# A change to a kernel

A Trainium2 kernel in raw Bass. Each change is traced through the code before it is run; then its result is given, and at the end why.

## The inputs

From the reference program:

~~~python
D_MODEL = 1024
BATCH = 1
SEQ = 1024
DEPTH = 2
DEC_BATCH = 8
DEC_SEQ = 8
PAST_LEN = 256
PAGE_SIZE = 128
N_A_LAYERS = DEPTH // 2
N_B_LAYERS = DEPTH - N_A_LAYERS
D_FF = 4 * D_MODEL
EPS = 1e-6
A_HEADS = 8
A_DK = D_MODEL // A_HEADS
A_DV = D_MODEL // A_HEADS
A_QK_W = A_HEADS * A_DK
A_V_W = A_HEADS * A_DV
A_CONV = 4
A_CHUNK = 64
A_CONV_W = 2 * A_QK_W + A_V_W
A_IN_W = A_CONV_W + A_V_W + 2 * A_HEADS
B_HEADS = 8
B_HD = D_MODEL // (2 * B_HEADS)
B_QK_W = B_HEADS * 2 * B_HD
B_V_W = B_HEADS * 2 * B_HD
ROPE_THETA = 500000.0
ROT_DIM = B_HD // 4
Q_BLOCK = 128
kernel_name = "yoco_gdn_diffattn_step"
~~~

The reference program's inputs, by name, type and shape:

~~~text
x_prompt: float32 [1, 1024, 1024]
x_sample: float32 [8, 8, 1024]
cache_k: float32 [20, 128, 8, 2, 64]
cache_v: float32 [20, 128, 8, 128]
page_table: int32 [8, 2]
state_delta: float32 [1, 8, 8, 128, 128]
state_conv: float32 [1, 8, 3, 3072]
ln_mix: float32 [2, 1024]
ln_mlp: float32 [2, 1024]
w_up: float32 [2, 1024, 4096]
w_down: float32 [2, 4096, 1024]
w_in_a: float32 [1, 1024, 4112]
conv_a: float32 [1, 4, 3072]
a_log: float32 [1, 8]
dt_bias: float32 [1, 8]
o_norm_a: float32 [1, 128]
w_out_a: float32 [1, 1024, 1024]
ln_kv: float32 [1024]
w_kv: float32 [1024, 2048]
k_norm: float32 [64]
w_q_b: float32 [1, 1024, 1024]
q_norm_b: float32 [1, 64]
lam_q1: float32 [1, 64]
lam_k1: float32 [1, 64]
lam_q2: float32 [1, 64]
lam_k2: float32 [1, 64]
subln_b: float32 [1, 128]
w_out_b: float32 [1, 1024, 1024]
~~~

## The kernel

This version passes the check below. Parts that the changes do not touch are left out, as marked.

~~~python
import math
import numpy as np
import concourse.bass as bass
from concourse import mybir
F32 = mybir.dt.float32
F32R = mybir.dt.float32r
BF16 = mybir.dt.bfloat16
I32 = mybir.dt.int32
ALU = mybir.AluOpType
ACT = mybir.ActivationFunctionType
AX = mybir.AxisListType
ds = bass.ds
P = 128
D = 1024
KC = D // P
# ... lines 16 to 20 left out
TP = 3 * GRP
WIDTH = [GRP, GRP, T - 2 * GRP]
H = 8
DH = D // H
FF = 4 * D
EPS = 1e-6
TAPS = 4
CONVW = 3 * D
U = SEQ // P + 1
# ... lines 30 to 55 left out
def rope_tables():
# ... lines 57 to 60 left out
    for m in range(2):
        for half in range(2):
            r = slice(m * B_HD + half * ROT // 2, m * B_HD + (half + 1) * ROT // 2)
            cos[r], sin[r] = np.cos(ang), np.sin(ang) * (2 * half - 1)
# ... lines 65 to 67 left out
        self.sem, self.per = nc.alloc_semaphore(name), per
    def at(self, i, k=None):
        v = i * self.per + (self.per if k is None else k)
        return max(v, 0) if isinstance(v, int) else v
class Slab:
    def __init__(self, n0, per=0, j=0):
# ... lines 74 to 76 left out
        self.half = n0 // 2 + (per // 2) * j
# ... lines 78 to 80 left out
def program(nc, x_prompt, x_sample, cache_k, cache_v, page_table, state_delta, state_conv,
            ln_mix, ln_mlp, w_up, w_down, w_in_a, conv_a, a_log, dt_bias, o_norm_a, w_out_a,
            ln_kv, w_kv, k_norm, w_q_b, q_norm_b, lam_q1, lam_k1, lam_q2, lam_k2, subln_b, w_out_b,
            y_prompt, y_sample, k_prompt, v_prompt, k_sample, v_sample,
# ... lines 85 to 87 left out
    class Region:
        def __init__(self, at):
            self.at = at
        def tensor(self, name, shape, dt=F32):
            size = int(np.prod(shape[1:])) * (2 if dt == BF16 else 4)
            t = nc.alloc_sbuf_tensor_at(name, shape, dt, offset=base + self.at)
            self.at += (size + 31) // 32 * 32
            assert self.at <= top, (name, self.at, top)
            return t
    mem = Region(0)
# ... lines 98 to 101 left out
    RAW = [mem.tensor(f"w_raw{s}", [P, KC, P]) for s in range(2)]
# ... lines 103 to 105 left out
    IDENT = mem.tensor("ident", [P, P])
# ... lines 107 to 111 left out
    work_at = mem.at
# ... lines 113 to 115 left out
    PS = nc.alloc_psum_tensor("ps", [P, 8, 512], F32)
# ... lines 117 to 121 left out
    def load_slab(sp, s, src, wide=False):
        dst = RAW[s.slot][:, :, :]
        if wide:
            dst = dst.rearrange("p (k a) c -> p k (a c)", a=2)
        sp.wait_ge(w_lo.sem, w_lo.at(s.n - 2))
        sp.dma_start(dst, src).then_inc(w_dma[s.slot], 16)
    def scale_slab(pool, s, g):
        pool.wait_ge(w_dma[s.slot], 16 * s.half + 16)
# ... lines 130 to 134 left out
    def hi_slab(act, s):
        act.wait_ge(w_scaled.sem, w_scaled.at(s.n))
        act.wait_ge(w_used.sem, w_used.at(s.n - 2))
        nc.scalar.activation(WH[s.slot][:, :, :], RAW[s.slot][:, :, :], ACT.Copy).then_inc(w_hi.sem, 1)
# ... lines 139 to 142 left out
    def slab_products(s, bank, xh, xl, ks, chunks, cols=None, first=True, last=True):
        for k in ks:
            for t, (w, x) in enumerate(((WH, xh), (WH, xl), (WL, xh))):
                wt = w[s.slot][:, k, :] if cols is None else \
                    w[s.slot][:, :, :].rearrange("p (k a) c -> p k (a c)", a=2)[:, k, cols]
                for g in range(3):
                    mm = nc.tensor.matmul(PS[:, bank + g, 0:WIDTH[g]], wt, x[:, k, g * GRP:g * GRP + WIDTH[g]],
                                          start=(k == 0 and t == 0), stop=(k == chunks - 1 and t == 2))
        return mm
# ... lines 152 to 157 left out
    mem = Region(work_at)
    XIN = [mem.tensor(f"x_in{i}", [P, D]) for i in range(4)]
# ... lines 160 to 167 left out
    SQ0 = mem.tensor("sq_token", [P, D])
    keep = Region(top - 12288)
# ... lines 170 to 185 left out
    t_tr = Steps(nc, "xy_transposed")
    t_hi = Steps(nc, "x_hi_and_y_copied_by_scalar")
    t_lo = Steps(nc, "x_lo_and_y_copied_by_vector")
# ... lines 189 to 198 left out
    def tile_width(t):
        return P if t < SEQ // P else NS
    def start_sync(sp):
        def const(dst, a, name):
            sp.dma_start(dst, nc.inline_tensor(np.ascontiguousarray(a), name).ap()).then_inc(c_in, 16)
        const(IDENT[:, :], np.eye(P, dtype=np.float32), "c_ident")
        xs = x_sample.rearrange("b q d -> (b q) d")
        for t in range(U):
            if t == 4:
# ... lines 208 to 213 left out
                for m in range(2):
                    c = slice(m * B_HD, (m + 1) * B_HD)
# ... lines 216 to 224 left out
            if t >= 4:
                sp.wait_ge(t_tr.sem, t_tr.at(t - 4))
                sp.wait_ge(t_ss.sem, t_ss.at(t - 4))
            w = tile_width(t)
            src = x_prompt[0, t * P:(t + 1) * P, :] if t < U - 1 else xs
            sp.dma_start(XIN[t % 4][0:w, :], src).then_inc(x_in[t % 4], 16)
    def start_tensor(pe):
        pe.wait_ge(c_in, 16 * N_CONST)
        for t in range(U):
            w = tile_width(t)
            pe.wait_ge(x_in[t % 4], 16 * (t // 4 + 1))
            pe.wait_ge(t_lo.sem, t_lo.at(t - 2))
            b = 4 + 2 * (t % 2)
            for k in range(KC):
                mm = nc.tensor.transpose(PS[:, b + k // 4, (k % 4) * P:(k % 4) * P + w],
                                         XIN[t % 4][0:w, k * P:(k + 1) * P], IDENT[0:w, 0:w])
            mm.then_inc(t_tr.sem, 1)
# ... lines 242 to 245 left out
        nc.tensor.transpose(PS[:, 3, 0:44], PROWS[:, :], IDENT[0:44, 0:44]).then_inc(s_tr.sem, 1)
        pe.wait_ge(s_cp.sem, s_cp.at(0))
        nc.tensor.transpose(PS[:, 3, 0:96], CROWS[:, :], IDENT[0:96, 0:96]).then_inc(s_tr.sem, 1)
# ... lines 249 to 251 left out
        pe.wait_ge(t_lo.sem, t_lo.at(U - 1))
        for r in range(24):
            mm = nc.tensor.transpose(PS[:, 4 + r // 12, (r % 12) * 24:(r % 12) * 24 + 24],
                                     SROWS[:, r * P:(r + 1) * P], IDENT[0:24, 0:24])
        mm.then_inc(s_tr.sem, 1)
    def sum_bcast(pe, t):
        pe.wait_ge(t_dg.sem, t_dg.at(t))
        w = tile_width(t)
# ... lines 260 to 263 left out
    def start_scalar(act):
        exp_ln_set()
        for t in range(U):
            w = tile_width(t)
# ... lines 268 to 273 left out
            act.wait_ge(t_tr.sem, t_tr.at(t))
            b = 4 + 2 * (t % 2)
            for half in range(2):
                ins = nc.scalar.activation(XH[:, 4 * half:4 * half + 4, t * P:t * P + w],
                                           PS[:, b + half, :].rearrange("p (k c) -> p k c", k=4)[:, :, 0:w], ACT.Copy)
            ins.then_inc(t_hi.sem, 1)
        act.wait_ge(s_tr.sem, s_tr.at(0))
        nc.scalar.activation(PAR[:, :], PS[:, 3, 0:44], ACT.Copy).then_inc(s_cp.sem, 1)
        act.wait_ge(s_tr.sem, s_tr.at(1))
        nc.scalar.activation(CW[:, :, :, :].rearrange("p a b c -> p (a b c)"), PS[:, 3, 0:96], ACT.Copy).then_inc(s_cp.sem, 1)
# ... lines 284 to 286 left out
        nc.scalar.activation(LAM[:, :], PS[:, 3, 0:2], ACT.Copy).then_inc(s_cp.sem, 1)
        act.wait_ge(s_tr.sem, s_tr.at(2))
        nc.scalar.activation(SCT[:, :, :, :, :].rearrange("p s h b w -> p (s h b w)").rearrange("p (k c) -> p k c", k=2),
                             PS[:, 4:6, 0:288], ACT.Copy).then_inc(s_cp.sem, 1)
    def start_vector(dve):
# ... lines 292 to 298 left out
        for t in range(U):
            w = tile_width(t)
            dve.wait_ge(t_ss.sem, t_ss.at(t))
            dve.wait_ge(t_bc.sem, t_bc.at(t - 2))
            nc.vector.tensor_scalar(DIAG[t % 2][0:w, 0:w], IDENT[0:w, 0:w], SSC[0:w, t:t + 1], None,
                                    ALU.mult).then_inc(t_dg.sem, 1)
            dve.wait_ge(t_hi.sem, t_hi.at(t))
            b = 4 + 2 * (t % 2)
            for half in range(2):
                c = (slice(None), slice(4 * half, 4 * half + 4), slice(t * P, t * P + w))
                ins = nc.vector.tensor_tensor(XL[c], PS[:, b + half, :].rearrange("p (k c) -> p k c", k=4)[:, :, 0:w],
                                              XH[c].bitcast(F32), ALU.subtract)
            ins.then_inc(t_lo.sem, 1)
# ... lines 312 to 320 left out
    mem = Region(work_at)
    RP = [mem.tensor(f"conv_in_prompt{i}", [P, TAPS - 1 + SEQ]) for i in range(2)]
    RS = [mem.tensor(f"conv_in_sample{i}", [P, NB, TAPS - 1 + NQ]) for i in range(2)]
    QKV = [mem.tensor(f"{n}_t", [P, UW]) for n in "qkv"]
# ... lines 325 to 337 left out
    mem.at = a_y + UW * 4
# ... lines 339 to 349 left out
    SB8 = Region(a_lt).tensor("state_sample", [P, NB, P])
    SQ = Region(a_at).tensor("squares", [P, TP])
    WT = Region(a_t).tensor("w_t", [P, U, P])
    DT = Region(a_u).tensor("decay_t", [P, UW])
    DB = Region(a_y).tensor("decay_beta_t", [P, UW])
    UZ = Region(a_y).tensor("u_by_batch", [NS, NB, P])
    RN = Region(a_k).tensor("head_rstd", [P, TP])
    mem = Region(a_lt)
# ... lines 358 to 373 left out
    def gates_sync(sp):
        sp.wait_ge(t_dg.sem, t_dg.at(U - 1))
        sp.wait_ge(s_cp.sem, s_cp.at(3))
        end = 4 * D + 2 * H
# ... lines 378 to 390 left out
    def gates_tensor(pe):
        pe.wait_ge(g_dve.sem, g_dve.at(0))
        pe.wait_ge(t_lo.sem, t_lo.at(U - 1))
# ... lines 394 to 402 left out
        for u in range(U):
            w = tile_width(u)
            mm = nc.tensor.transpose(PS[0:w, u // 3, (u % 3) * P:(u % 3 + 1) * P], BAF[:, u * P:u * P + w],
                                     IDENT[:, :])
# ... lines 407 to 417 left out
    def gates_scalar(act):
        act.wait_ge(g_pool.sem, g_pool.at(0))
        nc.scalar.activation(WBH[:, :, :], WBR[:, :, :], ACT.Copy).then_inc(g_act.sem, 1)
        act.wait_ge(t_bc.sem, t_bc.at(U - 1))
        nc.scalar.activation(RSTD[:, 0:SEQ].rearrange("p (a c) -> p a c", a=2), PS[:, 0:2, :], ACT.Ln,
                             scale=1.0 / D, bias=EPS).then_inc(n_ln.sem, 1)
        nc.scalar.activation(RSTD[:, SEQ:T], PS[:, 2, 0:NS], ACT.Ln, scale=1.0 / D, bias=EPS).then_inc(n_ln.sem, 1)
# ... lines 425 to 537 left out
    def cols(u, n=1):
        return slice(u * P, (u + n) * P)
# ... lines 540 to 543 left out
    def b3(bank, n=3):
        return PS[:, bank, 0:n * P].rearrange("p (u c) -> p u c", u=n)
    def in_slab(g, s):
        return Slab(4 * g + s) if isinstance(g, int) else Slab(4 + s, 4, g - 1)
    def half_rows(v):
        return slice(v * HB, (v + 1) * HB)
    def hcols(x, n=1):
        return slice(x * HB, (x + n) * HB)
# ... lines 552 to 557 left out
    def delta_sync(sp, h, g):
        if g is not None:
            for s in range(3):
                load_slab(sp, in_slab(g, s), w_in_a[0, :, ds(s * D + g * P, P)].rearrange("(k p) c -> p k c", p=P))
# ... lines 562 to 566 left out
        if g is not None:
            load_slab(sp, in_slab(g, 3), w_in_a[0, :, ds(3 * D + g * P, P)].rearrange("(k p) c -> p k c", p=P))
# ... lines 569 to 589 left out
    def delta_pre_tensor(pe, h):
        pe.wait_ge(d_hs.sem, d_hs.at(h))
        for G in range(NG):
            pe.wait_ge(a_ev.sem, a_ev.at(4 * h + 3, G + 1 + G // 2))
            for x in range(3):
                u = 3 * G + x
                mm = nc.tensor.matmul(PS[:, G, cols(x)], HS[:, 2, u:u + 1].to_broadcast([P, P]), IDENT[:, :],
# ... lines 597 to 599 left out
        for G in range(NG):
            if G == 2:
                pe.wait_ge(d_lt.sem, d_lt.at(h, 1))
            for other, bank in ((1, KK_BANK[G]), (0, QK_BANK[G])):
                for x in range(3):
                    c = cols(3 * G + x)
                    mm = nc.tensor.matmul(PS[:, bank, cols(x)], QKV[1][:, c], QKV[other][:, c], start=True, stop=True)
            mm.then_inc(d_kk.sem, 1)
        pe.wait_ge(a_si.sem, a_si.at(4 * h + 2))
        for G in range(NG):
            pe.wait_ge(d_ec.sem, d_ec.at(h, G + 1))
            pe.wait_ge(d_lt.sem, d_lt.at(h, G + 2))
            for x in range(3):
                u = 3 * G + x
                nc.tensor.transpose(PS[:, G, cols(x)], QKV[1][:, cols(u)], IDENT[:, :])
                mm = nc.tensor.transpose(PS[:, VT_BANK[G], cols(x)], QKV[2][:, cols(u)], IDENT[:, :])
# ... lines 616 to 630 left out
    def delta_levels_tensor(pe, h):
        def half(r):
# ... lines 633 to 675 left out
        for r in range(NR):
            half(r)
# ... lines 678 to 680 left out
        for G in range(NG):
# ... lines 682 to 684 left out
            for x in range(3):
                u = 3 * G + x
                mm = nc.tensor.matmul(PS[:, G, cols(x)], KB[:, u, :], UI[:, u, :], start=True, stop=True)
# ... lines 688 to 699 left out
    def scan_o(pe, h, t):
# ... lines 701 to 705 left out
        if t > 0:
            nc.tensor.matmul(PS[:, 4, 0:P], ST[t % 2][:, :], QD[:, cols(t)], start=True, stop=False)
        nc.tensor.matmul(PS[:, 4, 0:P], UU[t % 2][:, :], ATT[:, t, :], start=(t == 0), stop=True).then_inc(d_po.sem, 1)
        nc.tensor.matmul(PS[:, 5, 0:P], KD[:, t, :], UU[t % 2][:, :], start=True, stop=True).then_inc(d_ps.sem, 1)
    def scan_sample_u(pe, h):
        pe.wait_ge(d_uc.sem, d_uc.at(h, U - 1))
        pe.wait_ge(d_si, 16 * h + 16)
        last = U - 1
        nc.tensor.matmul(PS[:, 3, NS:P], VB[:, last, :], UI[:, last, NS:P], start=True, stop=True)
        for b in range(NB):
            nc.tensor.matmul(PS[:, 3, b * NQ:(b + 1) * NQ], SB8[:, b, :], WT[:, last, b * NQ:(b + 1) * NQ],
                             start=(b == 0), stop=False, skip_group_check=True)
        mm = nc.tensor.matmul(PS[:, 3, 0:NS], VB[:, last, :], UI[:, last, 0:NS], start=False, stop=True,
                              skip_group_check=True)
        mm.then_inc(d_pu.sem, 1)
    def scan_sample_o(pe, h):
        last = U - 1
        pe.wait_ge(d_uc.sem, d_uc.at(h, U))
        pe.wait_ge(d_oc.sem, d_oc.at(h, U - 1))
        nc.tensor.transpose(PS[:, 4, 0:P], U8T[:, :], IDENT[:, :]).then_inc(d_pu.sem, 1)
        for b in range(NB):
            nc.tensor.matmul(PS[:, 3, b * NQ:(b + 1) * NQ], SB8[:, b, :],
                             QD[:, last * P + b * NQ:last * P + (b + 1) * NQ],
                             start=(b == 0), stop=False, skip_group_check=True)
        pe.wait_ge(d_uc.sem, d_uc.at(h))
        mm = nc.tensor.matmul(PS[:, 3, 0:NS], U8[:, :], ATT[0:NS, last, 0:NS], start=False, stop=True,
                              skip_group_check=True)
        mm.then_inc(d_po.sem, 1)
    def scan_sample_state(pe, h):
        last = U - 1
        pe.wait_ge(d_uz.sem, d_uz.at(h))
        pe.wait_ge(d_st.sem, d_st.at(h, U - 1))
        for half in range(2):
            mm = nc.tensor.matmul(PS[:, 5 - half, :], KD[0:NS, last, :], UZ[:, 4 * half:4 * half + 4, :],
# ... lines 740 to 747 left out
    def delta_window_tensor(pe, h, g):
        for s in range(4):
# ... lines 750 to 757 left out
            for k in range(KC):
# ... lines 759 to 782 left out
                elif g is not None:
                    mm = slab_products(n, 0, XH, XL, [k], KC)
            if g is not None:
                mm.then_inc(w_used.sem, 1)
    def tail_tensor(pe, h, g):
# ... lines 788 to 792 left out
        for s in range(3):
            mm = nc.tensor.transpose(PS[0:27, 7, cols(s)], TAIL[:, s, :], IDENT[:, :])
        mm.then_inc(a_tp.sem, 1)
    def act_norm(act, sq, pe_s, ln, i, src, scale):
        nc.scalar.activation(SQ[:, :], src, ACT.Square).then_inc(sq.sem, 1)
# ... lines 798 to 812 left out
    def delta_main_scalar(act, h, slab):
        act.wait_ge(d_pu.sem, d_pu.at(h, 0))
        for G in range(NG):
            act.wait_ge(d_df.sem, d_df.at(h, G + 1))
            for x in range(3):
                u = 3 * G + x
                ins = nc.scalar.activation(DB[:, cols(u)], DT[:, cols(u)], ACT.Exp, bias=HS[:, 0, u:u + 1])
            ins.then_inc(d_ex.sem, 1)
            c = slice(G * GW, (G + 1) * GW)
# ... lines 822 to 826 left out
        for G in range(NG):
# ... lines 828 to 830 left out
            nc.scalar.activation(g3(VB, G), b3(VT_BANK[G]), ACT.Copy)
            act.wait_ge(d_sc.sem, d_sc.at(h, G + 1))
            for x in range(3):
                u = 3 * G + x
                ins = nc.scalar.activation(KD[:, u, :], PS[:, G, cols(x)], ACT.Copy, scale=HS[:, 4, u:u + 1])
            ins.then_inc(d_vk.sem, 1)
        for r in range(NR):
# ... lines 838 to 846 left out
            rows = slice(0, P) if L < LV - 1 else half_rows(1)
            nc.scalar.activation(gc(YY, G, n)[rows], PS[rows, G, 0:n * HB], ACT.Copy).then_inc(d_yc.sem, 1)
            if L == LV - 1:
                for v in range(2):
                    q = half_rows(v)
                    ins = nc.scalar.activation(g3(UI, G)[q, :, hcols(v)], UC[q, 3 * G:3 * G + 3, :], ACT.Copy)
                ins.then_inc(d_dc.sem, 1)
        for G in range(NG):
            act.wait_ge(d_pw.sem, d_pw.at(h, G + 1))
            act.wait_ge(d_py.sem, d_py.at(h))
            nc.scalar.activation(g3(WT, G), b3(G), ACT.Copy, scale=-1.0).then_inc(d_wc.sem, 1)
    def u_scalar(act, h, t):
        act.wait_ge(d_pu.sem, d_pu.at(h, t + 1))
        if t < U - 1:
# ... lines 861 to 864 left out
            nc.scalar.activation(UU[t % 2][:, :], PS[:, 3, 0:P], ACT.Copy, scale=HS[:, 1, t:t + 1]).then_inc(d_uc.sem, 1)
        else:
            nc.scalar.activation(U8T[:, :], PS[:, 3, 0:P], ACT.Copy).then_inc(d_uc.sem, 1)
            act.wait_ge(d_pu.sem, d_pu.at(h))
            nc.scalar.activation(U8[:, :], PS[0:NS, 4, 0:P], ACT.Copy, scale=HS[0:NS, 1, t:t + 1]).then_inc(d_uc.sem, 1)
    def o_scalar(act, h, t):
# ... lines 871 to 873 left out
        w = tile_width(t)
        nc.scalar.activation(OR[:, t * P:t * P + w],
                             PS[:, 4 if t < U - 1 else 3, 0:w], ACT.Copy).then_inc(d_oc.sem, 1)
    def delta_window_scalar(act, h, g):
        for s in range(4):
# ... lines 879 to 895 left out
            if s == 3:
# ... lines 897 to 904 left out
                if g is not None:
                    act.wait_ge(a_tp.sem, a_tp.at(g))
                    act.wait_ge(a_to, 32 * g)
                    nc.scalar.activation(TAILT[:, :, :].rearrange("p s c -> p (s c)"), PS[0:27, 7, 0:GW],
                                         ACT.Copy).then_inc(a_tc.sem, 1)
# ... lines 910 to 919 left out
    def delta_main_vector(dve, h, slab):
        dve.wait_ge(d_pu.sem, d_pu.at(h, 0))
        def differences(G):
            dve.wait_ge(d_pg.sem, d_pg.at(h, G + 1))
            for x in range(3):
                u = 3 * G + x
                ins = nc.vector.tensor_scalar(DT[:, cols(u)], PS[:, G, cols(x)], HS[:, 2, u:u + 1], 0.0,
# ... lines 927 to 954 left out
        for r in range(NR):
# ... lines 956 to 961 left out
            elif 4 <= r < 7:
                c = slice((r - 4) * GW, (r - 3) * GW)
# ... lines 964 to 981 left out
    def state_vector(dve, h, t):
# ... lines 983 to 993 left out
        for half in range(2):
            b = slice(4 * half, 4 * half + 4)
            nc.vector.tensor_tensor(SB8[:, b, :], SB8[:, b, :], PS[:, 5 - half, :].rearrange("p (b c) -> p b c", b=4),
                                    ALU.add).then_inc(d_st.sem, 1)
    def conv_tap(dve, h, g, s, w):
# ... lines 999 to 1006 left out
        for out, src in ((QKV[s][:, 0:SEQ], RP[s % 2][:, w:w + SEQ]),
                         (QKV[s][:, SEQ:T].rearrange("p (b q) -> p b q", b=NB), RS[s % 2][:, :, w:w + NQ])):
            if w == 0:
                ins = nc.vector.tensor_scalar(out, src, CWH[:, w, s:s + 1], None, ALU.mult)
            else:
                ins = nc.vector.scalar_tensor_tensor(out, src, CWH[:, w, s:s + 1], out, ALU.mult, ALU.add)
        ins.then_inc(a_cv.sem, 1)
    def evacuate(dve, g, s):
        n = in_slab(g, s).n
        if s == 3:
            dve.wait_ge(o_mu.sem, o_mu.at(g - 1))
            dve.wait_ge(w_used.sem, w_used.at(n))
            for b in range(3):
                c = slice(b * GRP, (b + 1) * GRP)
# ... lines 1021 to 1043 left out
    def qk_normed(dve, g, s):
        dve.wait_ge(q_ln.sem, q_ln.at(2 * g + s))
        src = QKV[s][:, 0:TP]
        nc.vector.scalar_tensor_tensor(src, src, DH ** -0.5 if s == 0 else 1.0, RN[:, :], ALU.mult,
# ... lines 1048 to 1121 left out
    def over_delta_heads(eng, body):
        body(0)
        with eng.Fori(1, H - 1) as h:
# ... lines 1125 to 1157 left out
        delta_window_vector(dve, None, 0)
        def body(h):
            dve.wait_ge(q_mu.sem, q_mu.at(2 * h + 1))
            delta_main_vector(dve, h, in_slab(h + 1, 0))
            delta_window_vector(dve, h, h + 1)
        over_delta_heads(dve, body)
        delta_main_vector(dve, H - 1, Slab(4 * H))
        delta_window_vector(dve, H - 1, None)
    def delta_all_gpsimd(pool):
        pool.wait_ge(s_cp.sem, s_cp.at(0))
        scale_slab(pool, Slab(0), G_MIX0)
        gates_gpsimd(pool)
        delta_window_gpsimd(pool, None, 0)
        def body(h):
            scale_slab(pool, in_slab(h + 1, 0), G_MIX0)
            delta_main_gpsimd(pool, h)
            delta_window_gpsimd(pool, h, h + 1)
        over_delta_heads(pool, body)
        scale_slab(pool, Slab(4 * H), None)
        delta_main_gpsimd(pool, H - 1)
        delta_window_gpsimd(pool, H - 1, None)
    mem = Region(mix_at)
    OL = mem.tensor("mix_lo", [P, H, TP], F32R)
    mem = Region(mix_at)
    HID0 = [mem.tensor(f"hidden0_{n}", [P, 4, TP], F32R) for n in ("hi", "lo")]
    mem = Region(work_at)
    OH = mem.tensor("mix_hi", [P, H, TP], F32R)
    ACC = mem.tensor("acc", [P, KC, TP])
# ... lines 1186 to 1192 stand in the diff
    def flat(ap):
        return ap.rearrange("p a c -> p (a c)")
    def chunk(t, m):
        return t[:, m, :] if isinstance(m, int) else flat(t[:, ds(m, 1), :])
    class Proj:
        def __init__(self, name, nb, w, mix_ready, next_gain):
            self.nb, self.w, self.next_gain = nb, w, next_gain
            self.mix_ready = mix_ready
            self.hi = Steps(nc, name + "_mix_hi")
            self.lo = Steps(nc, name + "_mix_lo")
            self.zero = Steps(nc, name + "_sum_zero")
            self.free = Steps(nc, name + "_out_read")
            self.new = Steps(nc, name + "_x_steps", 4)
            self.sq = Steps(nc, name + "_x_squared")
            self.sums = Steps(nc, name + "_square_sum")
        def slab(self, j, s):
            return Slab(self.nb + 2 * j + s) if isinstance(j, int) else Slab(self.nb + s, 2, j)
        def x_ready(self, eng, k):
            eng.wait_ge(self.new.sem, self.new.at(k))
        def load(self, sp, j, s):
            load_slab(sp, self.slab(j, s), self.w[:, ds(j * 2 * P + s * P, P)].rearrange("(k p) c -> p k c", p=P))
        def first_loads(self, sp):
            self.load(sp, 0, 0)
            self.load(sp, 0, 1)
        def sync(self, sp):
            with sp.Fori(1, KC // 2) as j:
                self.load(sp, j, 0)
                self.load(sp, j, 1)
        def tensor(self, pe):
            def body(j):
                for s in range(2):
                    n = self.slab(j, s)
                    pe.wait_ge(w_lo.sem, w_lo.at(n.n))
                    pe.wait_ge(self.free.sem, self.free.at(2 * j + s - 2))
                    for k in range(KC):
                        if isinstance(j, int) and s == 0:
                            pe.wait_ge(self.lo.sem, self.lo.at(k))
                        mm = slab_products(n, 3 * s, OH, OL, [k], KC)
                    mm.then_inc(w_used.sem, 1)
            body(0)
            with pe.Fori(1, KC // 2) as j:
                body(j)
        def scalar(self, act):
            self.mix_ready(act)
            for k in range(KC):
                nc.scalar.activation(OH[:, k, :], MIX[:, k, :], ACT.Copy).then_inc(self.hi.sem, 1)
# ... lines 1239 to 1247 left out
        def vector(self, dve):
# ... lines 1249 to 1253 left out
            def body(j):
                for s in range(2):
# ... lines 1256 to 1261 left out
                    nc.vector.tensor_tensor(grouped(t), banks(3 * s), grouped(chunk(XH, m).bitcast(F32)),
                                            ALU.add).then_inc(self.free.sem, 1)
                    dve.wait_ge(self.free.sem, self.free.at(m))
# ... lines 1265 to 1267 left out
                    nc.vector.tensor_scalar(chunk(ACC, m), t, 1.0, None, ALU.mult).then_inc(self.new.sem, 1)
# ... lines 1269 to 1286 left out
    class Mlp:
        def __init__(self, name, nb, layer, gain_col, before, next_gain, last):
            self.nb, self.layer, self.gain, self.next_gain, self.last = nb, layer, gain_col, next_gain, last
            self.before = before
            self.half = Steps(nc, name + "_down_half")
            self.free = Steps(nc, name + "_out_read")
# ... lines 1293 to 1301 left out
        def x_ready(self, eng, k):
            eng.wait_ge(self.xl.sem, self.xl.at(k))
        def steps(self, part, j):
            if part == "head":
                order, n, o, u, d, per = [("up", 0, 0)], 0, 0, 0, 0, (0, 0, 0, 0)
            elif part == "loop":
# ... lines 1308 to 1312 left out
            for kind, g, par in order:
                for s in range(4):
                    out.append((kind, g, par, s, Slab(self.nb + n, per[0], j), o + per[1] * j, o % 2,
# ... lines 1316 to 1320 left out
            after = [x[0] for x in out[1:]] + ["next" if part == "tail" else "up"]
            return [(*x, a) for x, a in zip(out, after)]
        def run(self, eng, body):
            def part(name, j):
                for x in self.steps(name, j):
                    body(name, *x)
            part("head", 0)
            with eng.Fori(0, 3) as j:
                part("loop", j)
            part("tail", 0)
# ... lines 1331 to 1336 left out
        def first_loads(self, sp):
            for s in range(2):
                self.load(sp, "up", 0, s, Slab(self.nb + s))
        def sync(self, sp):
            def body(part, kind, g, par, s, n, o, op, u, up, d, after):
                if part != "head" or s >= 2:
                    self.load(sp, kind, g, s, n)
            self.run(sp, body)
        def tensor(self, pe):
            def body(part, kind, g, par, s, n, o, op, u, up, d, after):
                first = part == "head" and s == 0
                pe.wait_ge(w_lo.sem, w_lo.at(n.n))
                if kind == "up":
                    pe.wait_ge(self.free.sem, self.free.at(o - 2))
                    for k in range(KC):
                        if first:
                            self.before.x_ready(pe, k)
                        mm = slab_products(n, 3 * op, XH, XL, [k], KC)
                    mm.then_inc(w_used.sem, 1)
                    if first:
                        pe.wait_ge(self.before.sums.sem, self.before.sums.at(KC - 1))
                        for c in range(3):
                            if c == 2:
                                pe.wait_ge(self.rs.sem, self.rs.at(0, 1))
                            nc.tensor.matmul(PS[:, 6 + c % 2, 0:WIDTH[c]], ONES[:, :], SQA[:, c * GRP:c * GRP + WIDTH[c]],
                                             start=True, stop=True).then_inc(self.ss.sem, 1)
                    return
                if s == 0:
# ... lines 1365 to 1373 stand in the diff
                if after != "next" or not self.last:
                    hi_slab(act, Next(n))
                if part == "head" and s == 0:
                    exp_ln_set()
                    for c in range(3):
                        act.wait_ge(self.ss.sem, self.ss.at(0, c + 1))
                        nc.scalar.activation(RSTD[:, c * GRP:c * GRP + WIDTH[c]], PS[:, 6 + c % 2, 0:WIDTH[c]], ACT.Ln,
                                             scale=1.0 / D, bias=EPS).then_inc(self.rs.sem, 1)
                    act.wait_ge(self.rs.sem, self.rs.at(0, 3))
                    nc.scalar.activation(RSTD[:, 0:T], RSTD[:, 0:T], ACT.Exp, scale=-0.5).then_inc(self.rs.sem, 1)
                if kind == "up":
                    t = TMP[up][:, :]
                    act.wait_ge(self.free.sem, self.free.at(o))
                    nc.scalar.activation(t, t, ACT.Square).then_inc(self.hid.sem, 1)
                    act.wait_ge(self.hid.sem, self.hid.at(u, 1))
                    nc.scalar.activation(HID[par][0][:, s, :], t, ACT.Copy).then_inc(self.hid.sem, 1)
                elif part == "tail" and g == 7 and not self.last:
                    for a in range(2):
                        m = 2 * s + a
                        act.wait_ge(self.free.sem, self.free.at(o + a))
                        nc.scalar.activation(XH[:, m, :], ACC[:, m, :], ACT.Copy).then_inc(self.xh.sem, 1)
                        act.wait_ge(self.sums.sem, self.sums.at(m, 0))
                        nc.scalar.activation(SQT[:, :], ACC[:, m, :], ACT.Square).then_inc(self.sq.sem, 1)
            self.run(act, body)
        def vector(self, dve):
            def body(part, kind, g, par, s, n, o, op, u, up, d, after):
                if after != "next" or not self.last:
                    lo_slab(dve, Next(n))
                if kind == "up":
                    dve.wait_ge(w_used.sem, w_used.at(n.n))
                    if part == "head" and s == 0:
                        dve.wait_ge(self.rs.sem, self.rs.at(0))
                    dve.wait_ge(self.lo.sem, self.lo.at(u - 2))
                    nc.vector.scalar_tensor_tensor(grouped(TMP[up][:, :]), banks(3 * op), 0.0, grouped(RSTD[:, :]),
                                                   ALU.max, ALU.mult).then_inc(self.free.sem, 1)
                    return
                for a in range(2):
                    m = 2 * s + a
                    if a == 0:
                        dve.wait_ge(self.half.sem, self.half.at(d))
                    else:
                        dve.wait_ge(w_used.sem, w_used.at(n.n))
                    if s == 0 and a == 0:
                        dve.wait_ge(self.free.sem, self.free.at(o, 0))
                    nc.vector.tensor_tensor(grouped(ACC[:, m, :]), banks(3 * ((op + a) % 2)), grouped(ACC[:, m, :]),
                                            ALU.add).then_inc(self.free.sem, 1)
                    if part == "tail" and g == 7 and not self.last:
# ... lines 1421 to 1424 left out
                        nc.vector.tensor_tensor(XL[:, m, :], ACC[:, m, :], XH[:, m, :].bitcast(F32), ALU.subtract
                                                ).then_inc(self.xl.sem, 1)
            self.run(dve, body)
        def gpsimd(self, pool):
            def body(part, kind, g, par, s, n, o, op, u, up, d, after):
                if after != "next":
                    scale_slab(pool, Next(n), self.gain if after == "up" else None)
                elif not self.last:
                    scale_slab(pool, Next(n), self.next_gain)
                if kind == "up":
                    pool.wait_ge(self.hid.sem, self.hid.at(u))
                    nc.gpsimd.tensor_tensor(HID[par][1][:, s, :], TMP[up][:, :], HID[par][0][:, s, :].bitcast(F32),
                                            ALU.subtract).then_inc(self.lo.sem, 1)
                elif part == "tail" and g == 7 and not self.last:
# ... lines 1439 to 1457 left out
    mlp1 = Mlp("mlp1", N_MLP1, 1, G_MLP1, proj_b, None, True)
    mem = Region(work_at)
# ... lines 1460 to 1464 left out
    KS = [KS0, KS1]
# ... lines 1466 to 1473 left out
    PT = [mem.tensor(f"probs_t{i}", [P, SEQ // P, P]) for i in range(2)]
# ... lines 1475 to 1491 left out
    PGT = Region(cw_at).tensor("page_numbers", [1, NB * NPG], I32)
    MASKF = Region(ks1_at).tensor("masks_f32", [P, 4 * P + NS])
    KCT = Region(probs1_at).tensor("cache_keys_t", [P, NB * NPG, P])
    VR = MIX[:, H - 1, :]
# ... lines 1496 to 1542 left out
    def att_load(sp, j, a, s):
        src = w_q_b[0] if s == 1 else w_kv
        off = a * P + (D if s == 2 else 0)
        load_slab(sp, att_slab(j, a, s), src[:, ds(j * 2 * P + off, P)].rearrange("(k p) c -> p k c", p=P))
# ... lines 1547 to 1549 left out
    def over_heads(eng, body):
        body(0, 0)
        body(0, 1)
        with eng.Fori(1, H // 2 - 1) as j:
# ... lines 1554 to 1559 left out
    def gcols(g):
        return slice(g * GRP, (g + 1) * GRP)
    def att_sync(sp):
# ... lines 1563 to 1568 left out
        for n, full in enumerate((np.eye(P), np.where(k > q, NEG, 0.0))):
            for part in range(2):
                rows = full[part * B_HD:(part + 1) * B_HD]
                mask[:, (2 * n + part) * P:(2 * n + part + 1) * P] = np.concatenate([rows, rows])
        q, k = (np.arange(P) % NS)[:, None], np.arange(NS)[None, :]
        mask[:, 4 * P:] = np.where((q // NQ == k // NQ) & (k % NQ <= q % NQ), 0.0, NEG)
        for dst, a, name in ((COS[:, :], tables[:, 0], "c_cos"), (SIN[:, :], tables[:, 1], "c_sin"),
# ... lines 1576 to 1578 left out
            sp.dma_start(dst, nc.inline_tensor(np.ascontiguousarray(a.astype(np.float32)), name).ap()).then_inc(b_in, 16)
# ... lines 1580 to 1583 left out
        def key_pages(h, before=None):
            head = ds(h, 1)
            for n in range(NB * NPG):
                src = cache_k[pages[n], :, head, :, :].rearrange("a t b m d -> (a t b) (m d)")
                if n == 0 and before is not None:
                    sp.wait_ge(b_pv.sem, b_pv.at(before, SAMPLE_AT + 1))
                sp.dma_start(CP[:, n, :], src).then_inc(b_kin, 16)
        def swap(a, i):
# ... lines 1592 to 1594 left out
            for m in range(2):
                one, two = (slice(m * B_HD + c * ROT // 2, m * B_HD + (c + 1) * ROT // 2) for c in range(2))
# ... lines 1597 to 1603 left out
        def body(j, a):
            h = 2 * j + a
            last = is_head(j, a, H - 1)
            if not last:
                att_load(sp, j, a + 1, 2)
            head, cols_h = ds(h, 1), ds(h * P, P)
            for n in range(NB * NPG):
                src = cache_v[pages[n], :, head, :].rearrange("a t b d -> (a t b) d")
# ... lines 1612 to 1615 left out
                sp.dma_start(CP[:, n, :], src).then_inc(b_vin, 16)
# ... lines 1617 to 1623 left out
            if last:
# ... lines 1625 to 1637 left out
    def map_rows(m):
        return slice(m * B_HD, (m + 1) * B_HD)
    def unit_products(s, bank, g, ks):
        for k in ks:
            for t, (w, x) in enumerate(((WH, XH), (WH, XL), (WL, XH))):
                mm = nc.tensor.matmul(PS[:, bank, 0:WIDTH[g]], w[s.slot][:, k, :], x[:, k, g * GRP:g * GRP + WIDTH[g]],
                                      start=(k == 0 and t == 0), stop=(k == KC - 1 and t == 2))
        return mm
    def kq_sum(pe, h, s, g, bank):
        i = 2 * h + s
        pe.wait_ge(b_sq.sem, b_sq.at(i, g + 1))
        nc.tensor.matmul(PS[:, bank, 0:GRP], BO64[:, :], SQB[:, (3 * s + g) % 2, :],
# ... lines 1650 to 1656 left out
    def scores(pe, h, a, i):
        K, Q = KS[a]
        d = slice((i % 4) * P, (i % 4 + 1) * P)
# ... lines 1660 to 1674 left out
        for part in range(2):
            for m in range(2):
                mm = nc.tensor.matmul(PS[:, score_bank(i, m) + i // 4, d], IDH[map_rows(m), part, :],
                                      MDH[map_rows(m), part, :], start=False, stop=part == 1)
                if part == 1:
                    mm.then_inc(b_s.sem, 1)
    def probs_transpose(pe, h, i):
# ... lines 1682 to 1686 left out
        for t in range(i + 1):
            mm = nc.tensor.transpose(PS[:, 4 + t // 4, (t % 4) * P:(t % 4 + 1) * P], PB[i % 2][:, 0, t * P:(t + 1) * P],
                                     IDENT[:, :])
# ... lines 1690 to 1710 left out
    def out_sum(pe, h, p):
        pe.wait_ge(b_oc.sem, b_oc.at(h, 2 * p + 2))
        i = out_tile(p)
        w = tile_width(i)
        mm = nc.tensor.matmul(PS[:, 6, SUMS:SUMS + w], ONES[:, :], SQO[p % 2][:, 0:w], start=True, stop=i == NT)
        if i < NT:
            mm = nc.tensor.matmul(PS[:, 6, SUMS:SUMS + w], SC[:, i, 3, 0:1].to_broadcast([P, P]), IDENT[:, :],
                                  start=False, stop=True)
        mm.then_inc(b_os.sem, 1)
    def att_first_head_tensor(pe):
        for s in range(3):
            n = att_slab(0, 0, s)
            pe.wait_ge(w_lo.sem, w_lo.at(n.n))
            if s == 1:
                pe.wait_ge(mlp0.free.sem, mlp0.free.at(95))
            if s == 2:
                pe.wait_ge(b_ev.sem, b_ev.at(0, 3))
            for k in range(KC):
# ... lines 1729 to 1740 left out
                mm = slab_products(n, 3 * (s % 2), XH, XL, [k], KC)
# ... lines 1742 to 1749 left out
    def att_tensor(pe):
        pe.wait_ge(mlp0.free.sem, mlp0.free.at(94))
        att_first_head_tensor(pe)
        def body(j, a):
            h = 2 * j + a
            first, last = is_head(j, a, 0), is_head(j, a, H - 1)
            K = KS[a][0]
            def cache_keys(r):
# ... lines 1758 to 1762 left out
                for x in range(4):
                    mm = nc.tensor.transpose(PS[:, 4 + r % 2, x * P:(x + 1) * P], CP[:, 4 * r + x, :], IDENT[:, :])
# ... lines 1765 to 1774 left out
            for g in range(3):
                for x in range(3):
                    u = 3 * g + x
                    w = tile_width(u)
                    mm = nc.tensor.transpose(PS[0:w, g, x * P:(x + 1) * P], K[:, u * P:u * P + w], IDENT[:, :])
# ... lines 1780 to 1785 left out
            for g, bank in enumerate((3, 7, 5)):
                if bank == 5:
                    pe.wait_ge(b_pc.sem, b_pc.at(h))
                for x in range(3):
                    u = 3 * g + x
                    w = tile_width(u)
                    mm = nc.tensor.transpose(PS[0:w, bank, x * P:(x + 1) * P], VR[:, u * P:u * P + w], IDENT[:, :])
# ... lines 1793 to 1813 left out
            if last:
# ... lines 1815 to 1908 left out
    def att_ln(act, h, s, g, bank):
# ... lines 1910 to 1913 left out
        nc.scalar.activation(RNB[:, gcols(g)], PS[:, bank, 0:GRP], ACT.Ln, scale=1.0 / B_HD, bias=EPS
# ... lines 1915 to 1920 left out
    def att_out(act, h, p):
        w = tile_width(out_tile(p))
# ... lines 1923 to 1925 left out
        nc.scalar.activation(OTB[p % 2][:, 0:w], PS[:, 6, 0:w], ACT.Copy).then_inc(b_oc.sem, 1)
        nc.scalar.activation(SQO[p % 2][:, 0:w], PS[:, 6, 0:w], ACT.Square).then_inc(b_oc.sem, 1)
    def att_out_rstd(act, h, p):
        w = tile_width(out_tile(p))
# ... lines 1930 to 1935 left out
    def att_scalar(act):
        exp_ln_set()
        hi_slab(act, att_slab(0, 0, 1))
        for c in range(3):
            act.wait_ge(b_sum.sem, b_sum.at(0, c + 1))
            nc.scalar.activation(RSTD[:, c * GRP:c * GRP + WIDTH[c]], PS[:, 6 + c % 2, 0:WIDTH[c]], ACT.Ln,
                                 scale=1.0 / D, bias=EPS).then_inc(b_rs.sem, 1)
# ... lines 1943 to 1956 left out
        def body(j, a):
            h = 2 * j + a
            first, last = is_head(j, a, 0), is_head(j, a, H - 1)
            def cache_keys(r):
# ... lines 1961 to 1963 left out
                nc.scalar.activation(KCT[:, 4 * r:4 * r + 4, :].rearrange("p n c -> p (n c)"), PS[:, 4 + r % 2, :],
                                     ACT.Copy).then_inc(b_pc.sem, 1)
            def to_token(dst, banks_of, ready, done, out_sem):
                act.wait_ge(out_sem, 32 * h)
                if dst is VT:
                    act.wait_ge(b_pv.sem, b_pv.at(h, 0))
                for g in range(3):
                    act.wait_ge(ready.sem, ready.at(h, g + 1))
                    b = banks_of[g]
                    if g < 2:
                        nc.scalar.activation(dst[:, 3 * g:3 * g + 3, :], b3(b), ACT.Copy).then_inc(done.sem, 1)
                    else:
                        nc.scalar.activation(dst[:, 6:8, :], b3(b, 2), ACT.Copy)
                        nc.scalar.activation(dst[0:NS, 8, :], PS[0:NS, b, 2 * P:3 * P], ACT.Copy).then_inc(done.sem, 1)
# ... lines 1978 to 2005 left out
            def probs_t(i):
# ... lines 2007 to 2011 left out
                dst = PT[i % 2][:, 0:i + 1, :].rearrange("p t c -> p (t c)")
                src = PS[:, 4:6, :].rearrange("p b c -> p (b c)")[:, 0:(i + 1) * P]
                nc.scalar.activation(dst, src, ACT.Copy).then_inc(b_tc.sem, 1)
# ... lines 2015 to 2017 left out
            nc.scalar.activation(PTS[:, 0:2, :].rearrange("p n c -> p (n c)"), PS[:, 5, 0:2 * NS], ACT.Copy)
            nc.scalar.activation(PTS[0:NS, 2, :], PS[0:NS, 5, 2 * NS:3 * NS], ACT.Copy).then_inc(b_sc.sem, 1)
            if last:
# ... lines 2021 to 2085 left out
    def att_vector(dve):
        def constants():
# ... lines 2088 to 2092 left out
            nc.vector.tensor_copy(IDB[:, :], IDENT[:, :]).then_inc(b_ct.sem, 1)
# ... lines 2094 to 2099 left out
        def unit_out(a, s, g, bank):
            dst = VR if s == 2 else KS[a][s][:, :]
            nc.vector.tensor_tensor(dst[:, gcols(g)], PS[:, bank, 0:GRP], RSTD[:, gcols(g)], ALU.mult
# ... lines 2103 to 2112 left out
        def mix(h, p):
            i = out_tile(p)
            w = tile_width(i)
# ... lines 2116 to 2149 left out
        def body(j, a):
            h = 2 * j + a
            first, last = is_head(j, a, 0), is_head(j, a, H - 1)
# ... lines 2153 to 2199 left out
            def unit(index, s, g, bank):
                dve.wait_ge(b_un.sem, b_un.at(h, index + 1))
                unit_out(n, s, g, bank)
            def last_unit(s, bank):
                dve.wait_ge(w_used.sem, w_used.at(att_slab(j, a + 1, s).n))
                unit_out(n, s, 2, bank)
            for i in range(NT):
                if i == 6 and not last:
# ... lines 2208 to 2210 left out
                if not last:
# ... lines 2212 to 2223 left out
                if not last:
# ... lines 2225 to 2238 left out
                    elif i == 5:
                        rope(n, h + 1, 0, 2)
                        normed(n, h + 1, 1)
                    elif i == 6:
                        rope(n, h + 1, 1, 0)
                    elif i == 7:
                        rope(n, h + 1, 1, 1)
                        rope(n, h + 1, 1, 2)
                        lo_slab(dve, att_slab(j, a + 2, 0))
                        last_unit(2, 7)
        over_heads(dve, body)
        mix(H - 1, NT - 1)
        mix(H - 1, NT)
    def att_gpsimd(pool):
        scale_slab(pool, att_slab(0, 0, 1), G_MIX1)
        scale_slab(pool, att_slab(0, 0, 2), G_KV)
        scale_slab(pool, att_slab(0, 1, 0), G_KV)
        scale_slab(pool, att_slab(0, 1, 1), G_MIX1)
        def body(j, a):
            if is_head(j, a, H - 1):
                return
            end = is_head(j, a, H - 2)
            scale_slab(pool, att_slab(j, a + 1, 2), G_KV)
            if end:
                pool.wait_ge(w_scaled.sem, w_scaled.at(att_slab(j, a + 1, 2).n))
                scale_slab(pool, att_slab(j, a + 2, 0), None)
            else:
# ... lines 2266 to 2300 stand in the diff
        delta_all_sync(sp)
        proj_a.sync(sp)
        mlp0.first_loads(sp)
        mlp0.sync(sp)
        att_first_loads(sp)
        att_sync(sp)
        proj_b.sync(sp)
        mlp1.first_loads(sp)
        mlp1.sync(sp)
        result_sync(sp)
        sp.wait_ge(d_so, 32 * H)
        sp.wait_ge(a_to, 32 * H)
        sp.wait_ge(b_ko, 32 * H)
        sp.wait_ge(b_vo, 32 * H)
    @block_stack.tensor
    def _(pe):
        start_tensor(pe)
        delta_all_tensor(pe)
        proj_a.tensor(pe)
        mlp0.tensor(pe)
        att_tensor(pe)
        proj_b.tensor(pe)
        mlp1.tensor(pe)
        result_tensor(pe)
    @block_stack.scalar
    def _(act):
        start_scalar(act)
        delta_all_scalar(act)
        proj_a.scalar(act)
        mlp0.scalar(act)
# ... lines 2331 to 2337 stand in the diff
        delta_all_vector(dve)
        proj_a.vector(dve)
        mlp0.vector(dve)
# ... lines 2341 to 2347 stand in the diff
        proj_a.gpsimd(pool)
        mlp0.gpsimd(pool)
        att_gpsimd(pool)
        proj_b.gpsimd(pool)
        mlp1.gpsimd(pool)
    block_cm.__exit__(None, None, None)
_INS = ["x_prompt", "x_sample", "cache_k", "cache_v", "page_table", "state_delta", "state_conv",
        "ln_mix", "ln_mlp", "w_up", "w_down", "w_in_a", "conv_a", "a_log", "dt_bias", "o_norm_a", "w_out_a",
        "ln_kv", "w_kv", "k_norm", "w_q_b", "q_norm_b", "lam_q1", "lam_k1", "lam_q2", "lam_k2", "subln_b", "w_out_b"]
_OUTS = [(1, SEQ, D), (NB, NQ, D), (1, SEQ, H, 2, B_HD), (1, SEQ, H, 2 * B_HD), (NB, NQ, H, 2, B_HD),
         (NB, NQ, H, 2 * B_HD), (1, 1, H, DH, DH), (1, NB, H, DH, DH), (1, 1, TAPS - 1, CONVW),
         (1, NB, TAPS - 1, CONVW)]
def kernel(**inputs):
    import concourse.bacc as _bacc
    from concourse.bass_utils import run_bass_kernel_spmd as _run
    nc = _bacc.Bacc("TRN2", target_bir_lowering=False, num_devices=1, dynamic_dma_scratch_size=1024)
    arrays, args = {}, []
    for name in _INS:
        a = np.ascontiguousarray(inputs[name])
        arrays[f"in_{name}"] = a
        args.append(nc.dram_tensor(f"in_{name}", a.shape, mybir.dt.from_np(a.dtype), kind="ExternalInput").ap())
    for i, shape in enumerate(_OUTS):
        args.append(nc.dram_tensor(f"out_{i}", shape, F32, kind="ExternalOutput").ap())
    program(nc, *args)
    r = _run(nc, [arrays], core_ids=[0])
    return tuple(r.results[0][f"out_{i}"] for i in range(len(_OUTS)))
~~~

## The check

Each version is built for the chip and then run in the instruction-level simulator with its race detector on. The run must end, and the outputs must be finite and agree with the reference within bounds. A version can fail by a data race, a semaphore race, a deadlock, NaN or inf, wrong values, a read of memory that it has not written, or a refusal by the build. The simulator fills memory that was never written with NaN and refuses most reads of bytes that still belong to an earlier tile.

## Change 1, to the kernel above

~~~diff
--- before.py
+++ after.py
@@ -1186,7 +1186,7 @@
     TMP = [mem.tensor(f"tmp{i}", [P, TP]) for i in range(2)]
     SQT = mem.tensor("sq_chunk", [P, TP])
     SQA = mem.tensor("sq_sum", [P, TP])
-    YT = Region(work_at).tensor("y_rows", [P, 2, D])
+    YT = Region(0).tensor("y_rows", [P, U, D])
     mem = Region(work_at)
     HID1 = [mem.tensor(f"hidden1_{n}", [P, 4, TP], F32R) for n in ("hi", "lo")]
     HID = [HID0, HID1]
@@ -1365,9 +1365,15 @@
                     pe.wait_ge(self.lo.sem, self.lo.at(4 * g + 3))
                 for a in range(2):
                     pe.wait_ge(self.free.sem, self.free.at(o + a - 2))
-                    mm = slab_products(n, 3 * ((op + a) % 2), HID[par][0], HID[par][1], range(4), 4,
-                                       cols=slice(a * P, (a + 1) * P))
+                    ending = self.last and part == "tail" and g == 7 and s == 3
+                    for k in range(4):
+                        mm = slab_products(n, 3 * ((op + a) % 2), HID[par][0], HID[par][1], [k], 4,
+                                           cols=slice(a * P, (a + 1) * P))
+                        if ending and k < 3:
+                            result_transposes(pe, 4 * a + k, 0)
                     mm.then_inc(self.half.sem if a == 0 else w_used.sem, 1)
+                    if ending:
+                        result_transposes(pe, 4 * a + 3, 0)
             self.run(pe, body)
         def scalar(self, act):
             def body(part, kind, g, par, s, n, o, op, u, up, d, after):
@@ -2266,35 +2272,54 @@
                 scale_slab(pool, att_slab(j, a + 2, 0), G_KV)
                 scale_slab(pool, att_slab(j, a + 2, 1), G_MIX1)
         over_heads(pool, body)
-    y_cp = [t_hi, t_lo]
     y_out = [nc.alloc_semaphore(f"y_out{i}") for i in range(2)]
     def result_sync(sp):
+        for half in range(2):
+            for t in range(U):
+                w = tile_width(t)
+                c = slice(half * 512, half * 512 + 512)
+                sp.wait_ge(t_hi.sem, t_hi.at((half + 1) * U + t))
+                if half == 1:
+                    sp.wait_ge(t_lo.sem, t_lo.at(U + t))
+                dst = y_prompt[0, t * P:(t + 1) * P, c] if t < U - 1 else y_sample.rearrange("b q d -> (b q) d")[:, c]
+                sp.dma_start(dst, YT[0:w, t, c]).then_inc(y_out[half], 16)
+        for half in range(2):
+            sp.wait_ge(y_out[half], 16 * U)
+    def result_transposes(pe, t, half):
+        w = tile_width(t)
+        if half == 0:
+            bank = 6 + t % 2
+            if t >= 2:
+                pe.wait_ge(t_hi.sem, t_hi.at(U + t - 2))
+        else:
+            bank = 2 * (t % 3)
+            if t >= 3:
+                pe.wait_ge(t_hi.sem, t_hi.at(2 * U + t - 3))
+                pe.wait_ge(t_lo.sem, t_lo.at(U + t - 3))
+        for k in range(4):
+            b, at = (bank, k) if half == 0 else (bank + k // 2, k % 2)
+            mm = nc.tensor.transpose(PS[0:w, b, at * P:(at + 1) * P], ACC[:, 4 * half + k, t * P:t * P + w],
+                                     IDENT[:, :])
+        mm.then_inc(t_tr.sem, 1)
+    def result_tensor(pe):
+        result_transposes(pe, U - 1, 0)
+        pe.wait_ge(mlp1.free.sem, mlp1.free.at(95))
+        for t in range(U):
+            result_transposes(pe, t, 1)
+    def result_scalar(act):
         for t in range(U):
             w = tile_width(t)
-            for c in y_cp:
-                sp.wait_ge(c.sem, c.at(U + t))
-            dst = y_prompt[0, t * P:(t + 1) * P, :] if t < U - 1 else y_sample.rearrange("b q d -> (b q) d")
-            sp.dma_start(dst, YT[0:w, t % 2, :]).then_inc(y_out[t % 2], 16)
-        sp.wait_ge(y_out[0], 16 * ((U + 1) // 2))
-        sp.wait_ge(y_out[1], 16 * (U // 2))
-    def result_tensor(pe):
-        pe.wait_ge(mlp1.free.sem, mlp1.free.at(95))
+            act.wait_ge(t_tr.sem, t_tr.at(U + t))
+            nc.scalar.activation(YT[0:w, t, 0:512], PS[0:w, 6 + t % 2, :], ACT.Copy).then_inc(t_hi.sem, 1)
         for t in range(U):
             w = tile_width(t)
-            b = 4 * (t % 2)
-            for c in y_cp:
-                pe.wait_ge(c.sem, c.at(U + t - 2))
-            for k in range(KC):
-                mm = nc.tensor.transpose(PS[0:w, b + k // 4, (k % 4) * P:(k % 4 + 1) * P],
-                                         ACC[:, k, t * P:t * P + w], IDENT[:, :])
-            mm.then_inc(t_tr.sem, 1)
-    def result_copy(eng, copy, half):
+            act.wait_ge(t_tr.sem, t_tr.at(2 * U + t))
+            nc.scalar.activation(YT[0:w, t, 512:768], PS[0:w, 2 * (t % 3), 0:256], ACT.Copy).then_inc(t_hi.sem, 1)
+    def result_vector(dve):
         for t in range(U):
             w = tile_width(t)
-            eng.wait_ge(t_tr.sem, t_tr.at(U + t))
-            if t >= 2:
-                eng.wait_ge(y_out[t % 2], 16 * (t // 2))
-            copy(YT[0:w, t % 2, half * 512:(half + 1) * 512], PS[0:w, 4 * (t % 2) + half, :]).then_inc(y_cp[half].sem, 1)
+            dve.wait_ge(t_tr.sem, t_tr.at(2 * U + t))
+            nc.vector.tensor_copy(YT[0:w, t, 768:1024], PS[0:w, 2 * (t % 3) + 1, 0:256]).then_inc(t_lo.sem, 1)
     @block_stack.sync
     def _(sp):
         start_sync(sp)
@@ -2331,7 +2356,7 @@
         att_scalar(act)
         proj_b.scalar(act)
         mlp1.scalar(act)
-        result_copy(act, lambda dst, src: nc.scalar.activation(dst, src, ACT.Copy), 0)
+        result_scalar(act)
     @block_stack.vector
     def _(dve):
         start_vector(dve)
@@ -2341,7 +2366,7 @@
         att_vector(dve)
         proj_b.vector(dve)
         mlp1.vector(dve)
-        result_copy(dve, nc.vector.tensor_copy, 1)
+        result_vector(dve)
     @block_stack.gpsimd
     def _(pool):
         delta_all_gpsimd(pool)
~~~

### Trace

1. The diff, in order.
 - Line 1189: `YT` moves from `Region(work_at)`, [P, 2, D], to `Region(0)`, [P, U, D].
 - `Mlp.tensor`: the down products run one k at a time; when `ending`, `result_transposes` is interleaved (t = 0..7, half 0).
 - `y_cp` is removed. `result_sync` issues two DMAs per token tile (512 columns each), on `y_out[half]`, with waits on `t_hi` and `t_lo`.
 - New `result_transposes`: banks 6/7 for half 0, bank pairs 0/1, 2/3, 4/5 for half 1; it increments `t_tr`.
 - `result_tensor`, `result_scalar` and `result_vector` replace the old result functions, and the callers change.

2. `YT` space and legality. U = 1024/128 + 1 = 9, so a partition holds 9·1024·4 = 36864 bytes, offsets 0..36863 from `base`. Lines 98 to 101, which hold the first tensors there, are left out. `XH` and `XL` persist across phases. T = 1088, so each takes at least 8·1088·4 = 34816 bytes; at offset 0, `XH` would lie under nearly all of `YT`, with at most 2048 bytes spilling into the next tensor. The printed lines show `RAW` and `IDENT` allocated later in the same region. Whether `YT` reaches either is not printed.

3. Taking `XH` and perhaps the head of `XL` as the victims: can anyone still read them when `YT` is first written? The first write is `YT[0:w, 0, 0:512]` in `result_scalar`, after `t_tr.at(U + 0)` = 10. That increment sits on a PE transpose issued after every `up` product of mlp1, and the Trainium skill's TensorE page states that MATMULs start and complete in program order. Earlier DVE reads in proj_b (`grouped(chunk(XH, m).bitcast(F32))`) precede `self.before.x_ready(pe, k)`, which the PE met in mlp1's head. With `self.last` true, the tail writes to `XH` and `XL` are skipped. No reader or writer remains among the printed lines.

4. Does splitting k change the accumulation? `slab_products(..., [k], 4)` gives `start` only at k = 0, t = 0 and `stop` only at k = 3, t = 2, as `range(4)` did. Between the pieces come transposes into banks 6/7. Accumulators use banks 0–2 or 3–5. By the Trainium skill's PSUM page a start clears bits only in its own bank and written quadrants, so the partial sums keep theirs. The final `mm` is that of k = 3, since no transpose replaces the variable; `half` and `w_used` increments stay on the right instruction.

5. Are ACC chunks 0..3 final when half 0 reads them? mlp1 has 32 up and 64 down outputs, 96 in all, matching `free.at(95)`. The last down group covers indices 88..95, m = 0..7. At s = 3, o = 94. The wait for a = 0 is `free.at(92)`, value 93, which covers indices 88..92, hence m = 0..4. Half 0 reads only `4 * half + k` = 0..3. DVE may still add into m = 5, 6 or 7: disjoint bytes of ACC. For a = 1 the wait is `free.at(93)`. The data dependence holds.

6. Order of tiles: a = 0 gives t = 0, 1, 2 and then 3; a = 1 gives 4, 5, 6 and then 7; `result_tensor` gives 8. `t_tr` stood at 9 after the start phase, so these raise it to 10..18. `result_scalar` waits for U + t + 1 = 10..18. Half 1 raises it to 19..27; both copy engines wait for 2U + t + 1 = 19..27. The numbering agrees.

7. Can the PE stall for ever inside the last slab? At t = 2 it waits for `t_hi.at(U)` = 10. ACT must be past `mlp1.scalar`. Its last work there is at s = 2, `hi_slab(act, Next(n))` for the s = 3 slab, waiting on `w_used.at(s.n - 2)`, which is s = 1. At s = 3, `after` is "next" and `last` holds, so nothing is issued. ACT therefore reaches `result_scalar` without needing the PE's s = 3 `w_used`, copies tile 0 after `t_tr` = 10, and raises `t_hi` to 10. At t = 7 the PE needs `t_hi` = 15, tile 5; at t = 8 it needs 16, tile 6. Each is already transposed. DVE's last adds need `half` and `w_used`, both issued ahead of the transposes they might wait behind. No cycle forms.

8. Banks 6 and 7: t = 0 and t = 1 carry no `t_hi` wait. Who used those banks last? mlp1's head sums, read by ACT into `RSTD`. DVE's first up evacuation waits `rs.at(0)`, then raises `free`, which the PE has waited on many times. Afterwards t writes the bank of t − 2 once ACT has copied it; ACT reads bank 6 while the PE fills bank 7. Closed by `pe.wait_ge(t_hi.sem, t_hi.at(U + t - 2))`.

9. Half 1: `pe.wait_ge(mlp1.free.sem, mlp1.free.at(95))` means value 96, so every accumulator bank 0–5 has been read and ACC chunks 4..7 are final. t = 0, 1, 2 take pairs 0/1, 2/3, 4/5. t = 3 reuses 0/1 after `t_hi` ≥ 2U + 1 = 19 (tile 0's half-1 ACT copy) and `t_lo` ≥ U + 1 = 10 (DVE copy). t = 8 takes 4/5 after `t_hi` ≥ 24 and `t_lo` ≥ 15, tile 5. ACT reads the even bank while DVE reads the odd one, so the two do not meet in a bank. Nor can ACT's late half-0 reads of banks 6/7 meet the PE.

10. Values: in half 1, k = 0, 1 go to the even bank, columns 0..255, copied to `512:768`; k = 2, 3 go to the odd bank, copied to `768:1024`. That is chunks 4, 5 and 6, 7 in order. Half 0 packs chunks 0..3 into 512 columns. For t = 8, w = 64: ACC columns 1024..1087, output rows 0..63, copies limited to `0:w`. Every read word has been written, and all operands are fp32 on engines that may access PSUM.

11. DMA out: half 0 waits `t_hi` ≥ U + t + 1; half 1 waits `t_hi` ≥ 2U + t + 1 and `t_lo` ≥ U + t + 1, so both writers of `512:1024` are covered. Each `YT` slice is written once, so removing the `y_out` waits from the copies leaves no reuse. Nine DMAs share one semaphore, which the DMA page warns about for intermediate counts; here the only wait is for the total, 16·9 = 144, which no subset can meet. Destination column halves are disjoint.

12. Names: `result_transposes` is defined in `program` after the class but before the block bodies call `mlp1.tensor`, so the closure is bound by then. `mlp0` never has `ending` true. `y_cp` and `result_copy` have no printed user left.

13. Weighing: no fault follows from the printed lines. The riskiest new access is the early read of ACC chunks 0..3 during the last slab, closed by `pe.wait_ge(self.free.sem, self.free.at(o + a - 2))`. The remaining doubt is the unprinted layout at offset 0. The forecast is that the version passes.

Verdict before the run: it passes the check (chance of passing: 88 in 100).

### Result

The version passed the check.

## Why change 1 passed

A near version failed with a data race:

~~~text
PsumBankConflict: PSUM bank conflict (core 0): Activation READ(ps) and the earlier DVE READ(ps) both use PSUM bank 0, partitions 0-31, and nothing orders them: the earlier instruction is DVE instruction #2287 and engine Activation is only synchronized with DVE instructions through #2286.
Prior Instruction I-21406 : DVE TensorCopy wait:S[xy_transposed]>=19 out=[dt.float32@y_rows_144_set+768:[[9216, 128], [1, 256]]] in=[dt.float32@ps_set+256:[[4096, 128], [1, 256]]]  update:S[x_lo_and_y_copied_by_vector]++1
[cut]
~~~

From that version to this one:

~~~diff
--- before.py
+++ after.py
@@ -2293,10 +2293,11 @@
                 pe.wait_ge(t_hi.sem, t_hi.at(U + t - 2))
         else:
-            bank = t % 6
-            if t >= 6:
-                pe.wait_ge(t_hi.sem, t_hi.at(2 * U + t - 6))
-                pe.wait_ge(t_lo.sem, t_lo.at(U + t - 6))
+            bank = 2 * (t % 3)
+            if t >= 3:
+                pe.wait_ge(t_hi.sem, t_hi.at(2 * U + t - 3))
+                pe.wait_ge(t_lo.sem, t_lo.at(U + t - 3))
         for k in range(4):
-            mm = nc.tensor.transpose(PS[0:w, bank, k * P:(k + 1) * P], ACC[:, 4 * half + k, t * P:t * P + w],
+            b, at = (bank, k) if half == 0 else (bank + k // 2, k % 2)
+            mm = nc.tensor.transpose(PS[0:w, b, at * P:(at + 1) * P], ACC[:, 4 * half + k, t * P:t * P + w],
                                      IDENT[:, :])
         mm.then_inc(t_tr.sem, 1)
@@ -2314,10 +2315,10 @@
             w = tile_width(t)
             act.wait_ge(t_tr.sem, t_tr.at(2 * U + t))
-            nc.scalar.activation(YT[0:w, t, 512:768], PS[0:w, t % 6, 0:256], ACT.Copy).then_inc(t_hi.sem, 1)
+            nc.scalar.activation(YT[0:w, t, 512:768], PS[0:w, 2 * (t % 3), 0:256], ACT.Copy).then_inc(t_hi.sem, 1)
     def result_vector(dve):
         for t in range(U):
             w = tile_width(t)
             dve.wait_ge(t_tr.sem, t_tr.at(2 * U + t))
-            nc.vector.tensor_copy(YT[0:w, t, 768:1024], PS[0:w, t % 6, 256:512]).then_inc(t_lo.sem, 1)
+            nc.vector.tensor_copy(YT[0:w, t, 768:1024], PS[0:w, 2 * (t % 3) + 1, 0:256]).then_inc(t_lo.sem, 1)
     @block_stack.sync
     def _(sp):
~~~

The tightest place is the second half of the output, where ScalarE copies columns `512:768` and VectorE copies `768:1024` of the same tile after the same `t_tr` value, with nothing ordering one against the other. The Trainium skill's PSUM page says that two engines touching one bank and quadrant at once collide, reads against reads included.

Here `b, at = (bank, k) if half == 0 else (bank + k // 2, k % 2)` puts chunks 4, 5 in an even bank and 6, 7 in the next, so ScalarE reads `2 * (t % 3)` and VectorE reads `2 * (t % 3) + 1`. Before a pair is refilled, the PE waits for both copies of tile t − 3 through `t_hi` and `t_lo`.

The near version kept all four chunks in bank `t % 6`; ScalarE read `0:256` and VectorE `256:512` of it. The message names that pair's kind: an Activation read and the DVE TensorCopy from `ps_set+256`, waiting on `xy_transposed` >= 19, which is tile 0 of half 1, both on bank 0. Disjoint columns did not help. The rule comes from the skill page and the message alike.

On a chip. No chip run of this version is shown, and a pass in the simulator leaves that open.

The trace in hindsight. Step 9 decided it: "ACT reads the even bank while DVE reads the odd one". The counts in steps 5 and 7 hold when recounted: `free` reaches 93 before the a = 0 products of the last slab, covering m = 0..4, and the PE's needs of 10, 15 and 16 on `t_hi` are met by tiles 0, 5 and 6. One sentence of step 7 is false: `half` and `w_used` are not both issued ahead of the transposes, since the `half` increment follows the transposes of t = 0, 1 and 2, and the `w_used` increment follows those of t = 4, 5 and 6, with their `t_hi` waits. Its conclusion that no cycle forms still stands, because those waits need only ACT's copies, and `result_scalar` waits on `t_tr` alone. Step 3 rested on left-out lines for the layout at offset 0; the result settles that doubt for the simulator, as it does the early read of ACC that step 13 ranked riskiest.

To carry over. When a change splits one PSUM tile's evacuation between ScalarE and VectorE, check that the two unordered reads fall in different banks or quadrants, not just different columns.
